# A change to a kernel

A Trainium2 kernel in Tile. Each change is traced through the code before it is run; then its result is given, and at the end why.

## The reference

~~~python
import numpy as np
def setup_inputs():
    N, E, D = 512, 65536, 1024
    return {
        "features": np.random.randn(N, D).astype(np.float32),
        "src": np.random.randint(0, N, size=(E,)).astype(np.int64),
        "dst": np.random.randint(0, N, size=(E,)).astype(np.int64),
        "w": np.random.randn(D, D).astype(np.float32),
    }
def reference(features, src, dst, w):
    N, D = features.shape
    src_feat = features[src]
    msg = src_feat @ w
    out = np.zeros((N, D), dtype=np.float32)
    np.add.at(out, dst, msg)
    return out.astype(np.float32)
import numpy as _np_drawn
_drawn = setup_inputs
def setup_inputs():
    _np_drawn.random.seed(125018694)
    return _drawn()
~~~

## The kernel

This version passes the check below.

~~~python
from contextlib import ExitStack
import concourse.bass as bass
import concourse.tile as tile
from concourse import bass_utils, mybir
from concourse._compat import with_exitstack
from concourse.masks import make_identity
F32 = mybir.dt.float32
F16 = mybir.dt.float16
BF16 = mybir.dt.bfloat16
F8 = mybir.dt.float8e5
I32 = mybir.dt.int32
I16 = mybir.dt.int16
Alu = mybir.AluOpType
Act = mybir.ActivationFunctionType
DR = mybir.MatmulPerfMode.DoubleRow
P = 128
N = 512
D = 1024
E = 65536
NT = E // P
NS = N // P
ND = D // P
LANES = 4
KR = 32
BK = 4
BT = LANES * BK
NB = NT // BT
GB = 2
WD, WS = 64, 32
NW = WS + WD
FAR = -(2.0 ** 32)
UNIT = 2.0 ** 14
ONE8_BF16 = 132 * 128 + 112
TURNED = ((0, 32), (32, 96))
SPREAD = ((128, 192), (320, 192))
NBT = sum(n for _, n in TURNED) // BT
def count_in_full(ctx, tc, sb, ring, psum, raw, f_sb, w_sb, ident, out):
    nc = tc.nc
    ft_sb = sb.tile([P, ND, NS, P], F16, name="ft_sb")
    h_sb = sb.tile([P, NS, D], F16, name="h_sb")
    for i in range(NS):
        ps = psum.tile([P, ND, P], F16, name="ft_ps", tag="bank")
        for m in range(ND):
            nc.tensor.transpose(ps[:, m, :], f_sb[:, i, m * P : (m + 1) * P], ident[:])
        nc.vector.tensor_copy(ft_sb[:, :, i, :], ps[:])
        for h in range(2):
            ps = psum.tile([P, 512], F32, name="h_ps", tag="bank")
            for m in range(ND):
                nc.tensor.matmul(
                    ps[:], ft_sb[:, m, i, :], w_sb[:, m, h * 512 : (h + 1) * 512], start=(m == 0), stop=(m == ND - 1)
                )
            nc.vector.tensor_copy(h_sb[:, i, h * 512 : (h + 1) * 512], ps[:])
    W = 4
    wide = sb.tile([P, N], I16, name="wide")
    nc.gpsimd.iota(wide[:], pattern=[[1, N]], base=0, channel_multiplier=0)
    zero = sb.tile([P, N], BF16, name="zero")
    nc.vector.memset(zero[:], 0.0)
    full = [psum.tile([P, N], F32, name=f"full{i}", tag="bank") for i in range(NS)]
    for i in range(NS):
        nc.tensor.matmul(full[i][:], zero[:, 0:P], zero[:], start=True, stop=False, skip_group_check=True)
    key = sb.tile([P, 2, W], I16, name="key")
    hot = sb.tile([P, 2, W, N], BF16, name="hot")
    with tc.For_i(0, NT, W) as t:
        nc.vector.tensor_copy(key[:, 0, :], raw[:, 1, bass.ds(t, W), 0])
        nc.vector.tensor_copy(key[:, 1, :], raw[:, 0, bass.ds(t, W), 0])
        for a in range(2):
            nc.vector.tensor_tensor(
                hot[:, a],
                wide[:].unsqueeze(1).broadcast_to([P, W, N]),
                key[:, a].unsqueeze(2).broadcast_to([P, W, N]),
                op=Alu.is_equal,
            )
        for u in range(W):
            for i in range(NS):
                nc.tensor.matmul(
                    full[i][:], hot[:, 0, u, 256 * (i // 2) + i % 2 : 256 * (i // 2) + 256 : 2], hot[:, 1, u, :],
                    start=False, stop=False, skip_group_check=True,
                )
    whole = sb.tile([P, N], I32, name="whole")
    part = sb.tile([P, N], I32, name="part")
    c16 = sb.tile([P, 2, NS, N], F16, name="c16")
    for i in range(NS):
        nc.tensor.matmul(full[i][:], zero[:, 0:P], zero[:], start=False, stop=True, skip_group_check=True)
        nc.vector.tensor_copy(whole[:], full[i][:])
        nc.vector.tensor_scalar(part[:], whole[:], 255, None, op0=Alu.bitwise_and)
        nc.vector.tensor_copy(c16[:, 0, i, :], part[:])
        nc.vector.tensor_scalar(part[:], whole[:], 8, None, op0=Alu.logical_shift_right)
        nc.vector.tensor_copy(c16[:, 1, i, :], part[:])
    for b in range(NS):
        o_sb = ring.tile([P, D], F32, name="o_full", tag="o_sb")
        for h in range(2):
            ps = [psum.tile([P, 512], F32, name=f"part_ps{a}", tag="bank") for a in range(2)]
            for a in range(2):
                for i in range(NS):
                    nc.tensor.matmul(
                        ps[a][:], c16[:, a, i, b * P : (b + 1) * P], h_sb[:, i, h * 512 : (h + 1) * 512],
                        start=(i == 0), stop=(i == NS - 1),
                    )
            o = o_sb[:, h * 512 : (h + 1) * 512]
            nc.vector.tensor_copy(o, ps[0][:])
            nc.vector.scalar_tensor_tensor(o, ps[1][:], 256.0, o, op0=Alu.mult, op1=Alu.add)
        nc.sync.dma_start(out[b * P : (b + 1) * P, :], o_sb[:])
@with_exitstack
def kernel_body(
    ctx: ExitStack,
    tc: tile.TileContext,
    features: bass.AP,
    src: bass.AP,
    dst: bass.AP,
    w: bass.AP,
    out: bass.AP,
):
    nc = tc.nc
    sb = ctx.enter_context(tc.tile_pool(name="sb", bufs=1))
    ring = ctx.enter_context(tc.tile_pool(name="ring", bufs=4))
    dram = ctx.enter_context(tc.tile_pool(name="dram", bufs=1, space=bass.MemoryType.DRAM))
    acc = ctx.enter_context(tc.tile_pool(name="acc", bufs=1, space=bass.MemoryType.PSUM))
    psum = ctx.enter_context(tc.tile_pool(name="psum", bufs=7, space=bass.MemoryType.PSUM))
    def bank(name, dtype=F32, cols=512):
        return psum.tile([P, cols], dtype, name=name, tag="bank")
    order = ExitStack()
    order.enter_context(tc.manual_schedule())
    v = nc.vector
    raw = sb.tile([P, 2, NT, 4], I16, name="raw")
    src_v = src.rearrange("(p j) -> p j", p=P)
    dst_v = dst.rearrange("(p j) -> p j", p=P)
    for lo, hi in ((0, 32), (32, 128), (128, NT)):
        nc.sync.dma_start(raw[:, 0, lo:hi], dst_v[:, lo:hi].bitcast(I16))
        nc.sync.dma_start(raw[:, 1, lo:hi], src_v[:, lo:hi].bitcast(I16))
    f_sb = sb.tile([P, NS, D], F16, name="f_sb")
    w_sb = sb.tile([P, ND, D], F16, name="w_sb")
    def load_f(a):
        nc.gpsimd.dma_start(
            f_sb[:, 2 * a : 2 * a + 2, :],
            features[256 * a : 256 * a + 256, :].rearrange("(p b) d -> p b d", b=2),
        )
    def load_w(h):
        nc.gpsimd.dma_start(
            w_sb[:, 4 * h : 4 * h + 4, :],
            w[512 * h : 512 * h + 512, :].rearrange("(m p) d -> p m d", p=P),
        )
    word = sb.tile([NW, 1], I16, name="word")
    nc.gpsimd.iota(word[:], pattern=[[0, 1]], base=0, channel_multiplier=1)
    ident = sb.tile([P, P], F16, name="ident")
    make_identity(nc, ident[:])
    identb = sb.tile([P, P], BF16, name="identb")
    nc.scalar.copy(identb[:], ident[:])
    ones = sb.tile([P, 1], F32, name="ones")
    nc.gpsimd.memset(ones[:], 1.0)
    row = sb.tile([P, 1], I32, name="row")
    nc.gpsimd.iota(row[:], pattern=[[0, 1]], base=0, channel_multiplier=1)
    blank = sb.tile([P, 512], BF16, name="blank")
    v.memset(blank[:], 0.0)
    junk = bank("junk")
    def warm(n):
        for _ in range(n):
            nc.tensor.matmul(junk[:], blank[:, 0:P], blank[:], start=True, stop=True)
    wkey = sb.tile([NW, 3], I16, name="wkey")
    codes = sb.tile([NW, LANES, KR], BF16, name="codes")
    v.memset(codes[:], 0.0)
    for j in range(3):
        v.tensor_scalar(wkey[:, j : j + 1], word[:], 2 * j, 3, op0=Alu.logical_shift_right, op1=Alu.bitwise_and)
    def rows4(x, n):
        return x.unsqueeze(1).broadcast_to([x.shape[0], LANES, n])
    def code(rows, first, step, n, keys, val):
        v.tensor_scalar(
            codes[rows, :, first : first + (n - 1) * step + 1 : step], rows4(keys, n),
            float(val), FAR, op0=Alu.not_equal, op1=Alu.mult,
        )
    def keep_code(c, name):
        o = sb.tile([P, NW], BF16, name=name)
        ps = psum.tile([P, NW], BF16, name="code_ps", tag="bank")
        nc.tensor.transpose(ps[:], c[:].rearrange("p a b -> p (a b)"), identb[0:NW, 0:NW])
        nc.scalar.copy(o[:], ps[:])
        return o
    dw, sw = slice(0, WD), slice(WD, NW)
    for k in range(4):
        code(dw, k, 8, 3, wkey[dw, :], k)
        code(sw, 4 + k, 8, 2, wkey[sw, 0:2], k)
        code(sw, 20 + k, 8, 1, wkey[sw, 2:3], k % 2)
        v.memset(codes[dw, :, 24 + k : 25 + k], 60.0 * 256.0 ** k)
    v.memset(codes[sw, :, 28:29], 1.0)
    warm(6)
    code_t = keep_code(codes, "code_t")
    warm(4)
    wbit = sb.tile([NW, 6], I16, name="wbit")
    codes2 = sb.tile([NW, LANES, KR], BF16, name="codes2")
    shift = sb.tile([P, 1], I32, name="shift")
    mask = sb.tile([P, 1], I32, name="mask")
    tmp = sb.tile([P, 1], I32, name="tmp")
    def spread_codes():
        v.memset(codes2[:], 0.0)
        for j in range(6):
            v.tensor_scalar(wbit[:, j : j + 1], word[:], j, 1, op0=Alu.logical_shift_right, op1=Alu.bitwise_and)
        for rows, r, n in ((dw, 0, 6), (sw, 12, 5)):
            v.tensor_scalar(codes2[rows, :, r : r + n], rows4(wbit[rows, 0:n], n), -FAR, FAR, op0=Alu.mult, op1=Alu.add)
            v.tensor_scalar(codes2[rows, :, r + 6 : r + 6 + n], rows4(wbit[rows, 0:n], n), FAR, None, op0=Alu.mult)
        v.memset(codes2[dw, :, 30:31], 1.0)
        v.memset(codes2[sw, :, 31:32], 1.0)
        v.tensor_scalar(row[:], row[:], KR - 1, None, op0=Alu.bitwise_and)
        v.tensor_scalar(tmp[:], row[:], 12.0, 12.0, op0=Alu.is_ge, op1=Alu.mult)
        v.tensor_tensor(shift[:], tmp[:], row[:], op=Alu.subtract)
        v.tensor_scalar(shift[:], shift[:], 14.0, 0.0, op0=Alu.add, op1=Alu.max)
        v.tensor_scalar(tmp[:], row[:], 30.0, -16385.0, op0=Alu.is_ge, op1=Alu.mult)
        v.tensor_scalar(mask[:], tmp[:], 16384.0, None, op0=Alu.add)
    spread_codes()
    x16 = sb.tile([P, 2, NT], I16, name="x16")
    odd = sb.tile([P, 2, NT], I16, name="odd")
    top = sb.tile([P, NT], I16, name="top")
    byte = sb.tile([P, NT], BF16, name="byte")
    todo = []
    def do(n):
        while n and todo:
            op = todo.pop(0)
            if callable(op):
                op()
                n -= 1
    def need(mark):
        while mark in todo:
            op = todo.pop(0)
            if callable(op):
                op()
    def bits(o, x, sh, m):
        todo.append(lambda: v.tensor_scalar(o, x, sh, m, op0=Alu.logical_shift_right, op1=Alu.bitwise_and))
    def mac(o, a, s, b):
        todo.append(lambda: v.scalar_tensor_tensor(o, a, s, b, op0=Alu.mult, op1=Alu.add))
    def lin(o, a, s, b):
        todo.append(lambda: v.tensor_scalar(o, a, float(s), float(b), op0=Alu.mult, op1=Alu.add))
    def source_byte(c):
        bits(odd[:, :, c], x16[:, :, c], 0, 1)
        bits(top[:, c], x16[:, 1, c], 8, 1)
        mac(top[:, c], top[:, c], 2.0, odd[:, 1, c])
        mac(top[:, c], odd[:, 0, c], 4.0, top[:, c])
        lin(byte[:, c], top[:, c], 12, 4)
    NTT = NBT * BT
    dig = sb.tile([P, 4, 2, NTT], I16, name="dig")
    feat = sb.tile([P, NTT // BK, KR, BK], BF16, name="feat")
    def prep_turned(lo, n):
        c = slice(lo, lo + n)
        g = slice(lo // BK, (lo + n) // BK)
        def by4(x):
            return x.rearrange("p (g t) -> p g t", t=BK)
        def hot4(k):
            todo.append(lambda: v.tensor_scalar(
                feat[:, g, k : KR : 4, :].rearrange("p g j t -> p j g t"),
                dig[:, :, :, c].rearrange("p j a (g t) -> p (j a) g t", t=BK),
                float(k), None, op0=Alu.is_equal))
        todo.append(lambda: v.tensor_copy(x16[:, :, c], raw[:, :, c, 0]))
        for j in range(3):
            bits(dig[:, j, :, c], x16[:, :, c], 3 + 2 * j, 3)
        bits(dig[:, 3, :, c], x16[:, :, c], 1, 3)
        bits(odd[:, :, c], x16[:, :, c], 0, 1)
        bits(top[:, c], x16[:, 1, c], 8, 1)
        hot4(0)
        mac(top[:, c], top[:, c], 2.0, odd[:, 1, c])
        hot4(1)
        mac(top[:, c], odd[:, 0, c], 4.0, top[:, c])
        hot4(2)
        lin(byte[:, c], top[:, c], 12, 4)
        hot4(3)
        mac(feat[:].bitcast(I16)[:, g, 28, :], by4(dig[:, 3, 1, c]), 1024.0, by4(byte[:].bitcast(I16)[:, c]))
        todo.append(("turned", lo))
    ftile = [None] * (NBT // GB)
    def transpose_feat(q):
        ps = psum.tile([P, GB, BK, P], BF16, name="feat_ps", tag="bank")
        for a in range(GB):
            lanes = slice((q * GB + a) * LANES, (q * GB + a + 1) * LANES)
            for k in range(BK):
                nc.tensor.transpose(
                    ps[:, a, k, :], feat[:, lanes, :, k].rearrange("p l r -> p (l r)"), identb[:]
                )
        ftile[q] = ring.tile([P, GB, BK, P], BF16, name="featT", tag="featT")
        return ps
    def keep_feat(q, ps):
        if q == 0:
            nc.scalar.copy(ftile[q][:, 0], ps[:, 0])
            nc.scalar.copy(ftile[q][:, 1], ps[:, 1])
        else:
            nc.scalar.copy(ftile[q][:], ps[:])
    spread = []
    def prep_spread(lo, n):
        c = slice(lo, lo + n)
        kp = sb.tile([P, 4, n], I16, name=f"kp{lo}")
        key = sb.tile([P, 2, n], I16, name=f"key{lo}")
        pos = sb.tile([P, 2, n], I16, name=f"pos{lo}")
        scr = dram.tile([4, P, n], I16, name=f"scr{lo}")
        rows = sb.tile([P, KR * n], I16, name=f"rows{lo}")
        spread.append((rows, n))
        todo.append(lambda: v.tensor_copy(x16[:, :, c], raw[:, :, c, 0]))
        bits(key[:], x16[:, :, c], 3, 63)
        lin(kp[:, 0:2, :], key[:], -63, 64 * 63)
        todo.append(lambda: nc.sync.dma_start(scr[0:2].rearrange("a p n -> p a n"), kp[:, 0:2, :]))
        bits(pos[:], x16[:, :, c], 1, 3)
        lin(kp[:, 2, :], pos[:, 0, :], 1024, ONE8_BF16)
        source_byte(c)
        mac(kp[:, 3, :], pos[:, 1, :], 1024.0, byte[:].bitcast(I16)[:, c])
        def send():
            nc.gpsimd.dma_start(scr[2:4].rearrange("a p n -> p a n"), kp[:, 2:4, :])
            for a, r0, r1 in ((0, 0, 12), (1, 12, 30)):
                for l in range(LANES):
                    line = scr[a : a + 1, KR * l : KR * l + KR, :].rearrange("a p n -> a (p n)")
                    nc.sync.dma_start(rows[KR * l + r0 : KR * l + r1, :], line.broadcast_to([r1 - r0, KR * n]))
            for l in range(LANES):
                nc.gpsimd.dma_start(
                    rows[KR * l + 30 : KR * l + 32, :], scr[2:4, KR * l : KR * l + KR, :].rearrange("a p n -> a (p n)")
                )
        todo.append(send)
        todo.append(("spread", lo))
    def place(b):
        b -= NBT
        for rows, n in spread:
            if b < n // BT:
                return rows, b * BK * P
            b -= n // BT
    def mask_rows(b):
        rows, c = place(b)
        r = rows[:, c : c + BK * P]
        v.tensor_scalar(r, r, shift[:], mask[:], op0=Alu.logical_shift_left, op1=Alu.bitwise_and)
    hot = [None] * NB
    def score(b):
        ps = [psum.tile([P, BK, NW], F32, name=f"score{l}", tag="bank", padded_shape=[P, BK, 128]) for l in range(LANES)]
        if b < NBT:
            t, cd = ftile[b // GB][:, b % GB].rearrange("p k e -> p (k e)"), code_t
        else:
            rows, c = place(b)
            t, cd = rows[:, c : c + BK * P].bitcast(BF16), code_s
        for k in range(BK):
            for l in range(LANES):
                r = slice(KR * l, KR * l + KR)
                nc.tensor.matmul(ps[l][:, k, :], t[r, k * P : (k + 1) * P], cd[r, :], start=True, stop=True)
        return ps
    def clip(b, ps):
        hot[b] = [ring.tile([P, BK, NW], I32, name=f"hot{l}", tag="hot", bufs=16) for l in range(LANES)]
        for l in range(LANES):
            if l % 2 == 0 or (b % 4 == 1 and l == 3) or b < 2:
                nc.scalar.activation(hot[b][l][:], ps[l][:], Act.Relu)
            else:
                v.tensor_scalar(hot[b][l][:], ps[l][:], 0.0, None, op0=Alu.max)
                do(2)
    cnt = acc.tile([P, 256], F32, name="cnt", tag="cnt", padded_shape=[P, 512])
    def count(b):
        for l in range(LANES):
            o8 = hot[b][l][:].rearrange("p k w -> p (k w)").bitcast(F8).rearrange("p (k c) -> p k c", k=BK)
            for k in range(0, BK, 2):
                nc.tensor.matmul(
                    cnt[:],
                    o8[:, k : k + 2, 4 * WD : 4 * NW],
                    o8[:, k : k + 2, 0 : 4 * WD],
                    start=(b == 0 and l == 0 and k == 0),
                    stop=(b == NB - 1 and l == LANES - 1 and k == BK - 2),
                    perf_mode=DR,
                )
    prep_turned(*TURNED[0])
    prep_turned(*TURNED[1])
    prep_spread(*SPREAD[0])
    prep_spread(*SPREAD[1])
    need(("turned", 0))
    keep_feat(0, transpose_feat(0))
    need(("turned", 32))
    AHEAD = 2
    for b in range(NB + AHEAD):
        if b == NBT - 2:
            code_s = keep_code(codes2, "code_s")
        ps = score(b) if b < NB else None
        nxt = b // GB + 1
        fps = None
        if b % GB == 0 and nxt < NBT // GB:
            fps = transpose_feat(nxt)
        if ps is not None:
            clip(b, ps)
        if b == 1:
            need(("spread", SPREAD[0][0]))
        if fps is not None:
            keep_feat(nxt, fps)
        if NBT <= b + 3 < NB:
            mask_rows(b + 3)
        if b >= AHEAD:
            count(b - AHEAD)
        if b == 14:
            go = sb.tile([1, 1], I16, name="go")
            nc.gpsimd.tensor_copy(go[:], x16[0:1, 0, NT - 1 : NT])
            load_f(0)
            load_f(1)
            load_w(0)
            load_w(1)
    v_i = sb.tile([P, 256], I32, name="v_i")
    v.tensor_scalar(v_i[:], cnt[:], UNIT, None, op0=Alu.mult)
    c_sb = sb.tile([P, NS, 2, 256], F16, name="c_sb")
    sums = sb.tile([P, 9], F32, name="sums")
    for i in range(NS):
        for j in range(2):
            k = 3 * i + 12 * j
            dig_i = sb.tile([P, 256], I32, name=f"dig{i}{j}")
            if k == 21:
                v.tensor_scalar(dig_i[:], v_i[:], k, None, op0=Alu.logical_shift_right)
            else:
                v.tensor_scalar(dig_i[:], v_i[:], k, 7, op0=Alu.logical_shift_right, op1=Alu.bitwise_and)
            nc.scalar.activation(
                c_sb[:, i, j, :], dig_i[:], Act.Copy, accum_out=sums[:, 2 * i + j : 2 * i + j + 1]
            )
    v.tensor_reduce(sums[:, 8:9], cnt[:], axis=mybir.AxisListType.X, op=Alu.max)
    v.tensor_scalar(sums[:, 8:9], sums[:, 8:9], 2.0**24 / UNIT, 2.0**20, op0=Alu.is_ge, op1=Alu.mult)
    rs = sb.tile([P, 1], F32, name="rs")
    v.tensor_reduce(rs[:], sums[:], axis=mybir.AxisListType.X, op=Alu.add)
    at_ps = [bank(f"at{m}") for m in range(ND - 1)]
    at_ps.append(acc.tile([P, 512], F32, name="at_last", tag="cnt"))
    for i in range(NS):
        for m in range(ND):
            nc.tensor.matmul(
                at_ps[m][:], f_sb[:, i, m * P : (m + 1) * P], c_sb[:, i].rearrange("p j c -> p (j c)"),
                start=(i == 0), stop=(i == NS - 1),
            )
    at_sb = sb.tile([P, ND, 2, 2, P], F16, name="at_sb")
    for m in range(ND):
        (v.tensor_copy if m % 2 else nc.scalar.copy)(at_sb[:, m].rearrange("p j b c -> p (j b c)"), at_ps[m][:])
    out_v = out.rearrange("(b p two) d -> two b p d", p=P, two=2)
    flag = sb.tile([1, 1], I32, name="flag")
    for n, (j, b) in enumerate(((0, 0), (0, 1), (1, 0), (1, 1))):
        o_sb = ring.tile([P, D], F32, name="o_sb", tag="o_sb")
        for h in range(2):
            c = slice(h * 512, h * 512 + 512)
            ps = bank("o_ps")
            for m in range(ND):
                nc.tensor.matmul(ps[:], at_sb[:, m, j, b, :], w_sb[:, m, c], start=(m == 0), stop=(m == ND - 1))
            (nc.scalar.copy if h == 0 else v.tensor_copy)(o_sb[:, c], ps[:])
            nc.sync.dma_start(out_v[j, b, :, c], o_sb[:, c])
        if n == 0:
            tot_ps = psum.tile([1, 1], F32, name="tot_ps", tag="bank", padded_shape=[P, 512])
            nc.tensor.matmul(tot_ps[:], rs[:], ones[:], start=True, stop=True)
            v.tensor_scalar(flag[:], tot_ps[:], float(E), None, op0=Alu.not_equal)
    order.close()
    over = nc.values_load(flag[0:1, 0:1], min_val=0, max_val=1)
    with tc.If(over > 0):
        count_in_full(ctx, tc, sb, ring, psum, raw, f_sb, w_sb, ident, out)
_INS = ['features', 'src', 'dst', 'w']
_OUTS = [((512, 1024), 'float32')]
def kernel(**inputs):
    import numpy as _np
    import concourse.bacc as _bacc
    import concourse.tile as _tile
    from concourse import mybir as _mybir
    from concourse.bass_utils import run_bass_kernel_spmd as _run
    nc = _bacc.Bacc("TRN2", target_bir_lowering=False, num_devices=1)
    arrays, args = {}, []
    for name in _INS:
        a = _np.ascontiguousarray(inputs[name])
        if a.dtype.kind in "iu":
            a = a.astype(_np.int64)
        arrays[f"in_{name}_dram"] = a
        args.append(nc.dram_tensor(f"in_{name}_dram", a.shape, _mybir.dt.from_np(a.dtype), kind="ExternalInput").ap())
    for i, (shape, dtype) in enumerate(_OUTS):
        dt = _mybir.dt.from_np(_np.dtype(dtype))
        args.append(nc.dram_tensor(f"out_{i}_dram", shape, dt, kind="ExternalOutput").ap())
    with _tile.TileContext(nc) as tc:
        kernel_body(tc, *args)
    r = _run(nc, [arrays], core_ids=[0])
    got = tuple(r.results[0][f"out_{i}_dram"] for i in range(len(_OUTS)))
    return got[0]
~~~

## The check

Each version is built for the chip and then run in the instruction-level simulator with its race detector on. The run must end, and the outputs must be finite and agree with the reference within bounds. A version can fail by a data race, a semaphore race, a deadlock, NaN or inf, wrong values, a read of memory that it has not written, or a refusal by the build. The simulator fills memory that was never written with NaN and refuses most reads of bytes that still belong to an earlier tile. Tile gives a tile its slot at its first write; tiles of one tag take their slots in the order in which the code first writes them, while other ready work may be reordered; a deadlock over slots is found when the kernel is built.

## Change 1, to the kernel above

~~~diff
--- before.py
+++ after.py
@@ -22,18 +22,16 @@
 ND = D // P
 LANES = 4
 KR = 32
+KU = 29
 BK = 4
 BT = LANES * BK
 NB = NT // BT
-GB = 2
+NG = NT // LANES
 WD, WS = 64, 32
 NW = WS + WD
 FAR = -(2.0 ** 32)
 UNIT = 2.0 ** 14
-ONE8_BF16 = 132 * 128 + 112
-TURNED = ((0, 32), (32, 96))
-SPREAD = ((128, 192), (320, 192))
-NBT = sum(n for _, n in TURNED) // BT
+CHUNKS = (32, 64, 96, 160, 160)
 def count_in_full(ctx, tc, sb, ring, psum, raw, f_sb, w_sb, ident, out):
     nc = tc.nc
     ft_sb = sb.tile([P, ND, NS, P], F16, name="ft_sb")
@@ -50,6 +48,17 @@
                     ps[:], ft_sb[:, m, i, :], w_sb[:, m, h * 512 : (h + 1) * 512], start=(m == 0), stop=(m == ND - 1)
                 )
             nc.vector.tensor_copy(h_sb[:, i, h * 512 : (h + 1) * 512], ps[:])
+    keys = sb.tile([P, 2, NT], I16, name="keys")
+    low = sb.tile([P, NT], I16, name="low")
+    nc.vector.tensor_copy(keys[:, 1, :], raw[:, 0, :, 0])
+    nc.vector.tensor_copy(low[:], raw[:, 1, :, 0])
+    nc.vector.tensor_scalar(keys[:, 0, :], low[:], 384, None, op0=Alu.bitwise_and)
+    nc.vector.tensor_scalar(low[:], low[:], 127, None, op0=Alu.bitwise_and)
+    half = sb.tile([P, 2, NT], I16, name="half")
+    nc.vector.tensor_scalar(half[:, 0, :], low[:], 1, None, op0=Alu.logical_shift_right)
+    nc.vector.tensor_scalar(half[:, 1, :], low[:], 1, 6, op0=Alu.bitwise_and, op1=Alu.logical_shift_left)
+    for a in range(2):
+        nc.vector.tensor_tensor(keys[:, 0, :], keys[:, 0, :], half[:, a, :], op=Alu.add)
     W = 4
     wide = sb.tile([P, N], I16, name="wide")
     nc.gpsimd.iota(wide[:], pattern=[[1, N]], base=0, channel_multiplier=0)
@@ -61,8 +70,8 @@
     key = sb.tile([P, 2, W], I16, name="key")
     hot = sb.tile([P, 2, W, N], BF16, name="hot")
     with tc.For_i(0, NT, W) as t:
-        nc.vector.tensor_copy(key[:, 0, :], raw[:, 1, bass.ds(t, W), 0])
-        nc.vector.tensor_copy(key[:, 1, :], raw[:, 0, bass.ds(t, W), 0])
+        nc.vector.tensor_copy(key[:, 0, :], keys[:, 0, bass.ds(t, W)])
+        nc.vector.tensor_copy(key[:, 1, :], keys[:, 1, bass.ds(t, W)])
         for a in range(2):
             nc.vector.tensor_tensor(
                 hot[:, a],
@@ -73,7 +82,7 @@
         for u in range(W):
             for i in range(NS):
                 nc.tensor.matmul(
-                    full[i][:], hot[:, 0, u, 256 * (i // 2) + i % 2 : 256 * (i // 2) + 256 : 2], hot[:, 1, u, :],
+                    full[i][:], hot[:, 0, u, i * P : (i + 1) * P], hot[:, 1, u, :],
                     start=False, stop=False, skip_group_check=True,
                 )
     whole = sb.tile([P, N], I32, name="whole")
@@ -113,7 +122,6 @@
     nc = tc.nc
     sb = ctx.enter_context(tc.tile_pool(name="sb", bufs=1))
     ring = ctx.enter_context(tc.tile_pool(name="ring", bufs=4))
-    dram = ctx.enter_context(tc.tile_pool(name="dram", bufs=1, space=bass.MemoryType.DRAM))
     acc = ctx.enter_context(tc.tile_pool(name="acc", bufs=1, space=bass.MemoryType.PSUM))
     psum = ctx.enter_context(tc.tile_pool(name="psum", bufs=7, space=bass.MemoryType.PSUM))
     def bank(name, dtype=F32, cols=512):
@@ -131,212 +139,129 @@
     w_sb = sb.tile([P, ND, D], F16, name="w_sb")
     def load_f(a):
         nc.gpsimd.dma_start(
-            f_sb[:, 2 * a : 2 * a + 2, :],
-            features[256 * a : 256 * a + 256, :].rearrange("(p b) d -> p b d", b=2),
+            f_sb[64 * a : 64 * a + 64], features.rearrange("(i q a) d -> a q i d", i=NS, a=2)[a]
         )
     def load_w(h):
         nc.gpsimd.dma_start(
             w_sb[:, 4 * h : 4 * h + 4, :],
             w[512 * h : 512 * h + 512, :].rearrange("(m p) d -> p m d", p=P),
         )
-    word = sb.tile([NW, 1], I16, name="word")
-    nc.gpsimd.iota(word[:], pattern=[[0, 1]], base=0, channel_multiplier=1)
+    lane_row = sb.tile([P, 1], I16, name="lane_row")
+    nc.gpsimd.iota(lane_row[:], pattern=[[0, 1]], base=0, channel_multiplier=1)
     ident = sb.tile([P, P], F16, name="ident")
     make_identity(nc, ident[:])
-    identb = sb.tile([P, P], BF16, name="identb")
-    nc.scalar.copy(identb[:], ident[:])
     ones = sb.tile([P, 1], F32, name="ones")
     nc.gpsimd.memset(ones[:], 1.0)
-    row = sb.tile([P, 1], I32, name="row")
-    nc.gpsimd.iota(row[:], pattern=[[0, 1]], base=0, channel_multiplier=1)
+    feats = [sb.tile([P, max(CHUNKS) // BK, KR, BK], BF16, name=f"feat{a}") for a in range(2)]
+    for a in range(2):
+        nc.gpsimd.memset(feats[a][:, :, KU:KR, :], 0.0)
     blank = sb.tile([P, 512], BF16, name="blank")
     v.memset(blank[:], 0.0)
     junk = bank("junk")
     def warm(n):
         for _ in range(n):
             nc.tensor.matmul(junk[:], blank[:, 0:P], blank[:], start=True, stop=True)
-    wkey = sb.tile([NW, 3], I16, name="wkey")
-    codes = sb.tile([NW, LANES, KR], BF16, name="codes")
+    wkey = sb.tile([P, 3, 3], I16, name="wkey")
+    codes = sb.tile([P, 3, KR], BF16, name="codes")
+    code_t = sb.tile([P, 3, KR], BF16, name="code_t")
     v.memset(codes[:], 0.0)
-    for j in range(3):
-        v.tensor_scalar(wkey[:, j : j + 1], word[:], 2 * j, 3, op0=Alu.logical_shift_right, op1=Alu.bitwise_and)
-    def rows4(x, n):
-        return x.unsqueeze(1).broadcast_to([x.shape[0], LANES, n])
-    def code(rows, first, step, n, keys, val):
+    for j in range(2):
         v.tensor_scalar(
-            codes[rows, :, first : first + (n - 1) * step + 1 : step], rows4(keys, n),
-            float(val), FAR, op0=Alu.not_equal, op1=Alu.mult,
+            wkey[:, :, j], lane_row[:].broadcast_to([P, 3]), 2 * j, 3,
+            op0=Alu.logical_shift_right, op1=Alu.bitwise_and,
         )
-    def keep_code(c, name):
-        o = sb.tile([P, NW], BF16, name=name)
-        ps = psum.tile([P, NW], BF16, name="code_ps", tag="bank")
-        nc.tensor.transpose(ps[:], c[:].rearrange("p a b -> p (a b)"), identb[0:NW, 0:NW])
-        nc.scalar.copy(o[:], ps[:])
-        return o
-    dw, sw = slice(0, WD), slice(WD, NW)
+    v.tensor_scalar(wkey[:, 0, 2:3], lane_row[:], 4, 1, op0=Alu.logical_shift_right, op1=Alu.bitwise_and)
+    v.tensor_scalar(wkey[:, 1, 2:3], wkey[:, 0, 2:3], 2.0, None, op0=Alu.add)
+    v.tensor_copy(wkey[:, 2, 2:3], wkey[:, 0, 2:3])
+    def code(o, keys, k):
+        v.tensor_scalar(o, keys, float(k), FAR, op0=Alu.not_equal, op1=Alu.mult)
     for k in range(4):
-        code(dw, k, 8, 3, wkey[dw, :], k)
-        code(sw, 4 + k, 8, 2, wkey[sw, 0:2], k)
-        code(sw, 20 + k, 8, 1, wkey[sw, 2:3], k % 2)
-        v.memset(codes[dw, :, 24 + k : 25 + k], 60.0 * 256.0 ** k)
-    v.memset(codes[sw, :, 28:29], 1.0)
-    warm(6)
-    code_t = keep_code(codes, "code_t")
-    warm(4)
-    wbit = sb.tile([NW, 6], I16, name="wbit")
-    codes2 = sb.tile([NW, LANES, KR], BF16, name="codes2")
-    shift = sb.tile([P, 1], I32, name="shift")
-    mask = sb.tile([P, 1], I32, name="mask")
-    tmp = sb.tile([P, 1], I32, name="tmp")
-    def spread_codes():
-        v.memset(codes2[:], 0.0)
-        for j in range(6):
-            v.tensor_scalar(wbit[:, j : j + 1], word[:], j, 1, op0=Alu.logical_shift_right, op1=Alu.bitwise_and)
-        for rows, r, n in ((dw, 0, 6), (sw, 12, 5)):
-            v.tensor_scalar(codes2[rows, :, r : r + n], rows4(wbit[rows, 0:n], n), -FAR, FAR, op0=Alu.mult, op1=Alu.add)
-            v.tensor_scalar(codes2[rows, :, r + 6 : r + 6 + n], rows4(wbit[rows, 0:n], n), FAR, None, op0=Alu.mult)
-        v.memset(codes2[dw, :, 30:31], 1.0)
-        v.memset(codes2[sw, :, 31:32], 1.0)
-        v.tensor_scalar(row[:], row[:], KR - 1, None, op0=Alu.bitwise_and)
-        v.tensor_scalar(tmp[:], row[:], 12.0, 12.0, op0=Alu.is_ge, op1=Alu.mult)
-        v.tensor_tensor(shift[:], tmp[:], row[:], op=Alu.subtract)
-        v.tensor_scalar(shift[:], shift[:], 14.0, 0.0, op0=Alu.add, op1=Alu.max)
-        v.tensor_scalar(tmp[:], row[:], 30.0, -16385.0, op0=Alu.is_ge, op1=Alu.mult)
-        v.tensor_scalar(mask[:], tmp[:], 16384.0, None, op0=Alu.add)
-    spread_codes()
+        code(codes[:, 0:2, k : k + 17 : 8], wkey[:, 0:2, :], k)
+        code(codes[:, 2, 4 + k : 13 + k : 8], wkey[:, 2, 0:2], k)
+        code(codes[:, 2, 20 + k : 21 + k], wkey[:, 2, 2:3], k % 2)
+        v.memset(codes[:, 0:2, 24 + k : 25 + k], 60.0 * 256.0 ** k)
+    v.memset(codes[:, 2, 28:29], 1.0)
+    v.transpose(code_t[:].rearrange("p g w -> p (g w)"), codes[:].rearrange("p g r -> p (g r)"))
+    warm(10)
     x16 = sb.tile([P, 2, NT], I16, name="x16")
-    odd = sb.tile([P, 2, NT], I16, name="odd")
-    top = sb.tile([P, NT], I16, name="top")
+    odd = sb.tile([P, NT], I16, name="odd")
+    field = sb.tile([P, NT], I16, name="field")
     byte = sb.tile([P, NT], BF16, name="byte")
     todo = []
-    def do(n):
-        while n and todo:
-            op = todo.pop(0)
-            if callable(op):
-                op()
-                n -= 1
-    def need(mark):
-        while mark in todo:
-            op = todo.pop(0)
-            if callable(op):
-                op()
-    def bits(o, x, sh, m):
-        todo.append(lambda: v.tensor_scalar(o, x, sh, m, op0=Alu.logical_shift_right, op1=Alu.bitwise_and))
-    def mac(o, a, s, b):
-        todo.append(lambda: v.scalar_tensor_tensor(o, a, s, b, op0=Alu.mult, op1=Alu.add))
-    def lin(o, a, s, b):
-        todo.append(lambda: v.tensor_scalar(o, a, float(s), float(b), op0=Alu.mult, op1=Alu.add))
-    def source_byte(c):
-        bits(odd[:, :, c], x16[:, :, c], 0, 1)
-        bits(top[:, c], x16[:, 1, c], 8, 1)
-        mac(top[:, c], top[:, c], 2.0, odd[:, 1, c])
-        mac(top[:, c], odd[:, 0, c], 4.0, top[:, c])
-        lin(byte[:, c], top[:, c], 12, 4)
-    NTT = NBT * BT
-    dig = sb.tile([P, 4, 2, NTT], I16, name="dig")
-    feat = sb.tile([P, NTT // BK, KR, BK], BF16, name="feat")
-    def prep_turned(lo, n):
+    ready = [0]
+    credit = [0.0]
+    def do():
+        op, ns, z = todo.pop(0)
+        op()
+        credit[0] -= ns
+        ready[0] = z or ready[0]
+    def spend(ns):
+        credit[0] += ns
+        while todo and credit[0] >= todo[0][1]:
+            do()
+    def need(z):
+        while ready[0] < z:
+            do()
+            credit[0] = max(credit[0], 0.0)
+    def then(op, n, rate, z=None):
+        todo.append((op, 70 + n * rate, z))
+    def bits(o, x, sh, m, n):
+        then(lambda: v.tensor_scalar(o, x, sh, m, op0=Alu.logical_shift_right, op1=Alu.bitwise_and), n, 0.26)
+    def mac(o, a, s, b, n):
+        then(lambda: v.scalar_tensor_tensor(o, a, s, b, op0=Alu.mult, op1=Alu.add), n, 1.04)
+    dig = sb.tile([P, 4, 2, NT], I16, name="dig")
+    rows = sb.tile([P, NG, P], BF16, name="rows")
+    def prep(a, lo, n):
         c = slice(lo, lo + n)
-        g = slice(lo // BK, (lo + n) // BK)
+        z = (lo + n) // BK
+        feat = feats[a % 2][:, 0 : n // BK]
         def by4(x):
             return x.rearrange("p (g t) -> p g t", t=BK)
         def hot4(k):
-            todo.append(lambda: v.tensor_scalar(
-                feat[:, g, k : KR : 4, :].rearrange("p g j t -> p j g t"),
-                dig[:, :, :, c].rearrange("p j a (g t) -> p (j a) g t", t=BK),
-                float(k), None, op0=Alu.is_equal))
-        todo.append(lambda: v.tensor_copy(x16[:, :, c], raw[:, :, c, 0]))
-        for j in range(3):
-            bits(dig[:, j, :, c], x16[:, :, c], 3 + 2 * j, 3)
-        bits(dig[:, 3, :, c], x16[:, :, c], 1, 3)
-        bits(odd[:, :, c], x16[:, :, c], 0, 1)
-        bits(top[:, c], x16[:, 1, c], 8, 1)
-        hot4(0)
-        mac(top[:, c], top[:, c], 2.0, odd[:, 1, c])
-        hot4(1)
-        mac(top[:, c], odd[:, 0, c], 4.0, top[:, c])
-        hot4(2)
-        lin(byte[:, c], top[:, c], 12, 4)
-        hot4(3)
-        mac(feat[:].bitcast(I16)[:, g, 28, :], by4(dig[:, 3, 1, c]), 1024.0, by4(byte[:].bitcast(I16)[:, c]))
-        todo.append(("turned", lo))
-    ftile = [None] * (NBT // GB)
-    def transpose_feat(q):
-        ps = psum.tile([P, GB, BK, P], BF16, name="feat_ps", tag="bank")
-        for a in range(GB):
-            lanes = slice((q * GB + a) * LANES, (q * GB + a + 1) * LANES)
-            for k in range(BK):
-                nc.tensor.transpose(
-                    ps[:, a, k, :], feat[:, lanes, :, k].rearrange("p l r -> p (l r)"), identb[:]
-                )
-        ftile[q] = ring.tile([P, GB, BK, P], BF16, name="featT", tag="featT")
-        return ps
-    def keep_feat(q, ps):
-        if q == 0:
-            nc.scalar.copy(ftile[q][:, 0], ps[:, 0])
-            nc.scalar.copy(ftile[q][:, 1], ps[:, 1])
-        else:
-            nc.scalar.copy(ftile[q][:], ps[:])
-    spread = []
-    def prep_spread(lo, n):
-        c = slice(lo, lo + n)
-        kp = sb.tile([P, 4, n], I16, name=f"kp{lo}")
-        key = sb.tile([P, 2, n], I16, name=f"key{lo}")
-        pos = sb.tile([P, 2, n], I16, name=f"pos{lo}")
-        scr = dram.tile([4, P, n], I16, name=f"scr{lo}")
-        rows = sb.tile([P, KR * n], I16, name=f"rows{lo}")
-        spread.append((rows, n))
-        todo.append(lambda: v.tensor_copy(x16[:, :, c], raw[:, :, c, 0]))
-        bits(key[:], x16[:, :, c], 3, 63)
-        lin(kp[:, 0:2, :], key[:], -63, 64 * 63)
-        todo.append(lambda: nc.sync.dma_start(scr[0:2].rearrange("a p n -> p a n"), kp[:, 0:2, :]))
-        bits(pos[:], x16[:, :, c], 1, 3)
-        lin(kp[:, 2, :], pos[:, 0, :], 1024, ONE8_BF16)
-        source_byte(c)
-        mac(kp[:, 3, :], pos[:, 1, :], 1024.0, byte[:].bitcast(I16)[:, c])
-        def send():
-            nc.gpsimd.dma_start(scr[2:4].rearrange("a p n -> p a n"), kp[:, 2:4, :])
-            for a, r0, r1 in ((0, 0, 12), (1, 12, 30)):
-                for l in range(LANES):
-                    line = scr[a : a + 1, KR * l : KR * l + KR, :].rearrange("a p n -> a (p n)")
-                    nc.sync.dma_start(rows[KR * l + r0 : KR * l + r1, :], line.broadcast_to([r1 - r0, KR * n]))
-            for l in range(LANES):
-                nc.gpsimd.dma_start(
-                    rows[KR * l + 30 : KR * l + 32, :], scr[2:4, KR * l : KR * l + KR, :].rearrange("a p n -> a (p n)")
-                )
-        todo.append(send)
-        todo.append(("spread", lo))
-    def place(b):
-        b -= NBT
-        for rows, n in spread:
-            if b < n // BT:
-                return rows, b * BK * P
-            b -= n // BT
-    def mask_rows(b):
-        rows, c = place(b)
-        r = rows[:, c : c + BK * P]
-        v.tensor_scalar(r, r, shift[:], mask[:], op0=Alu.logical_shift_left, op1=Alu.bitwise_and)
+            then(lambda: v.tensor_scalar(
+                feat[:, :, k : k + 25 : 4, :].rearrange("p g j t -> p j g t"),
+                dig[:].rearrange("p j a c -> p (j a) c")[:, 0:7, c].rearrange("p j (g t) -> p j g t", t=BK),
+                float(k), None, op0=Alu.is_equal), 7 * n, 0.26)
+        then(lambda: v.tensor_copy(x16[:, :, c], raw[:, :, c, 0]), 2 * n, 1.04)
+        x, xd, xs = x16[:, :, c], x16[:, 0, c], x16[:, 1, c]
+        bits(field[:, c], xs, 7, 3, n)
+        bits(odd[:, c], xd, 0, 1, n)
+        bits(dig[:, 0, :, c], x, 3, 3, 2 * n)
+        mac(field[:, c], odd[:, c], 4.0, field[:, c], n)
+        bits(dig[:, 1, :, c], x, 5, 3, 2 * n)
+        then(lambda: v.tensor_scalar(byte[:, c], field[:, c], 12.0, 4.0, op0=Alu.mult, op1=Alu.add), n, 0.26)
+        bits(dig[:, 2, 0, c], xd, 7, 3, n)
+        bits(dig[:, 2, 1, c], xs, 0, 1, n)
+        bits(dig[:, 3, :, c], x, 1, 3, 2 * n)
+        for k in range(4):
+            hot4(k)
+        mac(feat.bitcast(I16)[:, :, 28, :], by4(dig[:, 3, 1, c]), 1024.0, by4(byte[:].bitcast(I16)[:, c]), n)
+        def turn(g0, g1):
+            then(lambda: v.transpose(
+                rows[:, g0:g1, :].rearrange("p g e -> p (g e)").bitcast(I32),
+                feat[:, g0 - lo // BK : g1 - lo // BK].rearrange("p g r t -> p (g r t)").bitcast(I32)
+                .rearrange("p (g r t) -> p g t r", r=KR, t=2),
+            ), 16 * 4 * (g1 - g0), 1.04, g1)
+        for g0 in range(lo // BK, z, 8):
+            turn(g0, min(g0 + 8, z))
     hot = [None] * NB
     def score(b):
         ps = [psum.tile([P, BK, NW], F32, name=f"score{l}", tag="bank", padded_shape=[P, BK, 128]) for l in range(LANES)]
-        if b < NBT:
-            t, cd = ftile[b // GB][:, b % GB].rearrange("p k e -> p (k e)"), code_t
-        else:
-            rows, c = place(b)
-            t, cd = rows[:, c : c + BK * P].bitcast(BF16), code_s
         for k in range(BK):
             for l in range(LANES):
-                r = slice(KR * l, KR * l + KR)
-                nc.tensor.matmul(ps[l][:, k, :], t[r, k * P : (k + 1) * P], cd[r, :], start=True, stop=True)
+                r = slice(KR * l, KR * l + KU)
+                nc.tensor.matmul(
+                    ps[l][:, k, :], rows[r, b * BK + k, :], code_t[r].rearrange("r g w -> r (g w)"), start=True, stop=True
+                )
         return ps
     def clip(b, ps):
         hot[b] = [ring.tile([P, BK, NW], I32, name=f"hot{l}", tag="hot", bufs=16) for l in range(LANES)]
         for l in range(LANES):
-            if l % 2 == 0 or (b % 4 == 1 and l == 3) or b < 2:
+            if l in (() if b < 6 else (1, )):
+                v.tensor_scalar(hot[b][l][:], ps[l][:], 0.0, None, op0=Alu.max)
+            else:
                 nc.scalar.activation(hot[b][l][:], ps[l][:], Act.Relu)
-            else:
-                v.tensor_scalar(hot[b][l][:], ps[l][:], 0.0, None, op0=Alu.max)
-                do(2)
+        spend((1400 if b < 6 else 800))
     cnt = acc.tile([P, 256], F32, name="cnt", tag="cnt", padded_shape=[P, 512])
     def count(b):
         for l in range(LANES):
@@ -350,35 +275,18 @@
                     stop=(b == NB - 1 and l == LANES - 1 and k == BK - 2),
                     perf_mode=DR,
                 )
-    prep_turned(*TURNED[0])
-    prep_turned(*TURNED[1])
-    prep_spread(*SPREAD[0])
-    prep_spread(*SPREAD[1])
-    need(("turned", 0))
-    keep_feat(0, transpose_feat(0))
-    need(("turned", 32))
+    for a, n in enumerate(CHUNKS):
+        prep(a, sum(CHUNKS[:a]), n)
     AHEAD = 2
     for b in range(NB + AHEAD):
-        if b == NBT - 2:
-            code_s = keep_code(codes2, "code_s")
-        ps = score(b) if b < NB else None
-        nxt = b // GB + 1
-        fps = None
-        if b % GB == 0 and nxt < NBT // GB:
-            fps = transpose_feat(nxt)
-        if ps is not None:
-            clip(b, ps)
-        if b == 1:
-            need(("spread", SPREAD[0][0]))
-        if fps is not None:
-            keep_feat(nxt, fps)
-        if NBT <= b + 3 < NB:
-            mask_rows(b + 3)
+        if b < NB:
+            need((b + 1) * BK)
+            clip(b, score(b))
         if b >= AHEAD:
             count(b - AHEAD)
         if b == 14:
             go = sb.tile([1, 1], I16, name="go")
-            nc.gpsimd.tensor_copy(go[:], x16[0:1, 0, NT - 1 : NT])
+            nc.gpsimd.tensor_copy(go[:], x16[0:1, 0, ready[0] * BK - 1 : ready[0] * BK])
             load_f(0)
             load_f(1)
             load_w(0)
~~~

### Trace

1. The diff, in its order.
 - Constants: `KU = 29`, `NG = 128`, `CHUNKS = (32, 64, 96, 160, 160)`, sum 512. GB, TURNED, SPREAD and NBT go.
 - `count_in_full`: new `keys`, `low`, `half`; key reads move to `keys`; the lhsT slice becomes `i*P:(i+1)*P`.
 - The DRAM pool goes. `load_f` writes 64 partitions per half.
 - `lane_row` replaces `word`; `identb` and `row` go; `feats` has two tiles, with rows 29..31 memset by GpSimd.
 - `codes` and `code_t` are [P,3,32], turned by `v.transpose`.
 - The `todo` queue gets costs; `rows` is [P,128,128] BF16, filled by DVE transposes viewed as I32.
 - `score` uses 29 rows per lane; `clip` redistributes engines; the main loop calls `need`.
 - The `go` index depends on `ready[0]`.

2. Source mapping. The output view `(b p two)` is untouched and concerns w's product rows, which are destinations. The counts have PSUM partition = `o8[..., 256:384]`, 32 source words × 4 bytes = 128 rows, and columns = 64 destination words × 4 bytes = 256. Does `load_f` match the new source bits? A source word is now s bits 3,4 (`dig0`), 5,6 (`dig1`), and bit 0 (`dig[:,2,1]`). Position within the word is bits 1,2. Partition is 4*word + pos.
 Word w = d0 + 4*d1 + 16*bit0, so the partition is 64*bit0 + 16*(bits 5,6) + 4*(bits 3,4) + (bits 1,2) = 64*(s&1) + ((s>>1)&63). Bits 7,8 form i.
 `features.rearrange("(i q a) d -> a q i d", i=4, a=2)[a]` gives s = i*128 + q*2 + a, written to partition 64a+q. This agrees.

3. The digit field. `field` = s bits 7,8 plus 4*(dst bit 0). `byte` = 12*field + 4. The old `top` was 2*s8 + s0 + 4*d0, so the i index occupied the same two bits. The scale therefore stays 3*i + 12*j, matching `k = 3 * i + 12 * j`.

4. Destination mapping. Word bits are dst 3..8, position is dst bits 1,2, and dst bit 0 is j. Column = 4*word + pos = dst>>1, and the output is two*1 + 2*(128b+p). This agrees and is unchanged.

5. Fallback keys. `keys[:,0]` = (s&384) + (low>>1) + ((low&1)<<6), which is i*128 + 64*s0 + bits 1..6. The lhsT slice i*P then selects chunk i in the partition order of f_sb. `h_sb` is built from `f_sb[:, i]`, so it is consistent. The add on int16 values below 512 is exact. Its in-place output has identical addresses. The `half` instruction uses bitwise_and then a shift of 1-bit values, both bit operations. Space for the three tiles is 2048+1024+2048 bytes.

6. Codes layout. `codes[:, g, r]`, partition p: within each 32-partition quadrant the transpose works on 32×32 blocks. Input free size is 96, so block g columns r move to partition r, column w = p%32, at block g. Thus `code_t[32l + r, g, w]` = codes[32l + w, g, r]. Words 0..31 are g 0, 32..63 are g 1, and source words are g 2; total 96 = NW. `wkey` from `lane_row` 0..127: j=0 takes bits 0,1; j=1 bits 2,3; key 2 is bit 4. In quadrant l, p = 32l + w, and bits 0..4 are w for every l. `wkey[:,1,2:3]` adds 2 for bit 5. Correct.
 Does every partition of `wkey[:,2,2:3]` get written? Yes, by the copy. `lane_row[:].broadcast_to([P,3])` and output `wkey[:, :, j]` are both [P,3].

7. Code values. `codes[:,0:2,k:k+17:8]` addresses r = k, k+8, k+16 with keys [P,2,3]: shapes match. Row r = 8j + k. The feature `feat[:, :, k:k+25:4]` addresses r = k, k+4,...,k+24, seven rows, with dig flattened (j a): rows 8j + 4a + k. For a=0, j=0..2: destination rows k, k+8, k+16. For a=1, j=0,1: 4+k, 12+k, matching `4+k:13+k:8`. For j=2, a=1: 20+k against source bit 0, matching `code(... 20+k, k % 2)`. When k=2 or 3, key k%2 matches, yet feature digit 2 or 3 never occurs because `dig[:,2,1]` is 0 or 1. When k=0 or 1, the key is exact. Row 24+k is j=3, a=0, the destination position, with 60·256^k. Slice end k+25 ≤ 28 excludes row 28. Row 28 is the mac: 1024*pos + byte bits.
 For k=3, `20+k:21+k` is 23, inside 32. Codes for g 0,1 at rows 4..7, 12..15, 20..23 and 28 remain zero, and g 2 at 24..27 remains zero.

8. Are `code`'s scores unaffected by the unequal flag? A mismatch adds FAR, relu gives 0; destination score is 60·256^k, source score is the BF16 from row 28 with 256^pos. Byte bits: byte = 12*field+4 as BF16 is written by the ALU to a BF16 tile as a value, for field 0..7: 4,16,28,...,88, each exact in 8 bits. Adding 1024 = 8<<7 to the bits multiplies by 2^8 per pos. This is unchanged from the old mac.

9. The feature transposes. `feats` element (g, r, t), BF16; as I32 two t values form one word, t' in 0,1. View `(g r t) -> g t r` with r=32 gives blocks indexed (g, t') of 32 columns r. The 32×32 block transpose moves (partition 32l+e, r) to (partition 32l+r, column e), as 4-byte words of two events. Destination `rows[:, g0:g1, :]` as I32 has 64 words per g: block (g,t') takes words 32t'..+32, that is BF16 columns 64t' + 2e + (t&1). So each g holds 4 t × 32 e = 128 events for lane l. Each row slot g carries for lane l 128 distinct events. All r share the same permutation, so a matmul with 128 columns as M is correct. Over 4 lanes × 128 groups × 128 = 65536 events: complete. Rows 29..31 of a block are transposed zeros. `rows[r,...]` only uses 29 rows.
 Legality: does the 4-byte DVE transpose permit a 3-D input and a flat output? Input is `(g r t)` split as [P, g, 2, 32] while the output is [P, g*64]. Element counts are 8*64 = 512 on both. Dimension numbers differ: 4-D input against 2-D output. Whether the builder compares shapes is not printed; the Trainium skill does not say. The count 16*4*(g1-g0) equals the 64 words per g.

10. Shared `feats[a % 2]`: chunk 2 rewrites feats[0] after chunk 0's turns in the queue, same engine, FIFO, with Tile tracking the tile history. Chunk 2 hot4 follows chunk 1's turns. GpSimd's memset covers rows 29..31 of all 40 groups before any turn. Every row read by turn (0..31) is written: 0..27 by hot4, 28 by mac, 29..31 by the memset. The view `feats[a][:, :, KU:KR, :]` spans everything.
 dig columns `[:,0:7,c]`: (j a) for j=3,a=0 is index 6, included. `dig[:,3,1]` goes to mac only. All are written for each c before hot4.

11. Is `manual_schedule` a deadlock risk? In-order emission: `need((b+1)*4)` runs turns before score b. First: need(4) pops chunk 0 until ready=8. Chunk 1: 64/4=16 gives z=24; chunk 2 gives z=48; chunk 3: 88; chunk 4: 128. At b=31, need(128) is met by the last turn. Turn slots: 48..88 is five steps of 8. No popped empty list. `credit` spending never skips items.
 `z or ready[0]` keeps the maximum, since g1 rises.

12. PSUM tags. Seven banks: score takes 4 per b, with `junk` ahead. `code_ps` and `feat_ps` are gone, so pressure falls. Bank conflict of four row tiles: each lane writes its own tile. Row slices start at 32l with 29 rows, a K of 29, legal by start partition 0/32/64/96. The hot ring of 16 holds 4 batches; count(b-2) follows clip b, so at clip(b) the slots of b-4 are needed, already counted at iteration b-2.

13. `go` reads `x16[0:1, 0, ready*4-1]` at b=14. ready ≥ 60 there, since need(60) has run; chunk 3 ends at column 352 and z steps 56,64. `ready` = 64 gives index 255, inside chunk 3 (192..351), written by the chunk-wide copy. More credit only raises it to turned groups. The read is of written bytes.

14. Space per partition: `feats` 2 × 40·32·4·2 = 20480; `rows` 32768; `dig` 8192; `raw` 4096; the old rows tiles (24576) and feat (8192) and kp go. Growth is about 25 KiB. In sum: f_sb 8 KiB, w_sb 16, rows 32, feats 20, dig 8, raw 4, x16/odd/field/byte 5, hot ring 16×1536=24, o_sb rings 16, digit tiles 8 plus v_i 1, c_sb 4, at_sb 8, blank/ident/identity 2; about 156 KiB. The fallback adds ft_sb 8, h_sb 8, wide/zero 2, hot 8, key, whole/part 4, c16 8, new 5: 43 KiB. Total about 199 KiB against ≈208.

15. That margin is large enough to be in doubt, so add bytes. raw 4096, f_sb 8192, w_sb 16384, ident 256, feats 20480, blank 1024, x16 2048, odd/field/byte 3072, dig 8192, rows 32768, v_i 1024, c_sb 4096, dig_i 8×1024=8192, at_sb 8192: 118016. Small tiles: `codes`/`code_t` 384 and about ten small ones, under 1.5 KiB. hot 24576, o_sb 4×4096=16384: 158976. featT's ring is gone. Fallback: 8192+8192+1024+1024+8192+2048+2048+8192+2048+1024+2048 = 44032. Sum 203008 plus 1.5 KiB ≈ 204.5 KB, that is ≈200 KiB. Eight KiB remain.

16. Removed waits. The DRAM scratch round trip went with its DMAs, and every new transfer is on-chip through tracked tiles. `load_f` now writes two partition halves, both before the at matmuls. `features` source is [64, 4, 1024] and destination f_sb[64a:64a+64] is [64,4,1024]; the FP32-to-F16 cast is issued from gpsimd, the only queue the Trainium skill (DMA: Bandwidth & Descriptors) allows for it.

17. NaN through the I32 view: does transposing bits as int32 convert through fp32? The VectorE skill page says compute is fp32 with integers exact only below 2^24, but a transpose goes through the reshape block. A BF16 pair as int32 can exceed 2^24, so an ALU conversion could corrupt low bits. The transpose is data movement; the Trainium skill does not state a conversion for it. This is the open point.

18. Weighing. Index mapping, written bytes, slots and space all close. The riskiest new access is the I32 transpose of `feats` into `rows`; it closes by the `p g t r` view, which lines up each 32-column block, and by the memset of `KU:KR`. Remaining doubt lies in shape acceptance and bit-exactness of that transpose. The forecast is a pass.

Verdict before the run: it passes the check (chance of passing: 77 in 100).

### Result

The version passed the check. It also gave the right result on a Trainium2 chip.

## Why change 1 passed

A near version read memory that it had not written, or went out of bounds:

~~~text
RuntimeError: Attempt to read data for sbuf tensor rows_132 (id: 21) accessed memory that's uninitialized
~~~

From that version to this one (the hunks that bear on the fault; 10 others are left out):

~~~diff
--- before.py
+++ after.py
@@ -171,54 +185,62 @@
     warm(10)
     x16 = sb.tile([P, 2, NT], I16, name="x16")
-    odd = sb.tile([P, 2, NT], I16, name="odd")
-    top = sb.tile([P, NT], I16, name="top")
+    odd = sb.tile([P, NT], I16, name="odd")
+    field = sb.tile([P, NT], I16, name="field")
     byte = sb.tile([P, NT], BF16, name="byte")
     todo = []
-    def do(n):
-        while n and todo:
-            op = todo.pop(0)
-            if callable(op):
-                op()
-                n -= 1
-    def bits(o, x, sh, m):
-        todo.append(lambda: v.tensor_scalar(o, x, sh, m, op0=Alu.logical_shift_right, op1=Alu.bitwise_and))
-    def mac(o, a, s, b):
-        todo.append(lambda: v.scalar_tensor_tensor(o, a, s, b, op0=Alu.mult, op1=Alu.add))
-    def lin(o, a, s, b):
-        todo.append(lambda: v.tensor_scalar(o, a, float(s), float(b), op0=Alu.mult, op1=Alu.add))
+    ready = [0]
+    credit = [0.0]
+    def do():
+        op, ns, z = todo.pop(0)
+        op()
+        credit[0] -= ns
+        ready[0] = z or ready[0]
+    def spend(ns):
+        credit[0] += ns
+        while todo and credit[0] >= todo[0][1]:
+            do()
+    def need(z):
+        while ready[0] < z:
+            do()
+            credit[0] = max(credit[0], 0.0)
+    def then(op, n, rate, z=None):
+        todo.append((op, 70 + n * rate, z))
+    def bits(o, x, sh, m, n):
+        then(lambda: v.tensor_scalar(o, x, sh, m, op0=Alu.logical_shift_right, op1=Alu.bitwise_and), n, 0.26)
+    def mac(o, a, s, b, n):
+        then(lambda: v.scalar_tensor_tensor(o, a, s, b, op0=Alu.mult, op1=Alu.add), n, 1.04)
     dig = sb.tile([P, 4, 2, NT], I16, name="dig")
     rows = sb.tile([P, NG, P], BF16, name="rows")
-    def prep(lo, n):
+    def prep(a, lo, n):
         c = slice(lo, lo + n)
         z = (lo + n) // BK
-        feat = ring.tile([P, n // BK, KR, BK], BF16, name="feat", tag="feat", bufs=2, padded_shape=[P, max(CHUNKS) // BK, KR, BK])
+        feat = feats[a % 2][:, 0 : n // BK]
         def by4(x):
             return x.rearrange("p (g t) -> p g t", t=BK)
         def hot4(k):
-            todo.append(lambda: v.tensor_scalar(
-                feat[:, :, k : KR : 4, :].rearrange("p g j t -> p j g t"),
-                dig[:, :, :, c].rearrange("p j a (g t) -> p (j a) g t", t=BK),
-                float(k), None, op0=Alu.is_equal))
-        todo.append(lambda: v.tensor_copy(x16[:, :, c], raw[:, :, c, 0]))
-        for j in range(3):
-            bits(dig[:, j, :, c], x16[:, :, c], 3 + 2 * j, 3)
-        bits(dig[:, 3, :, c], x16[:, :, c], 1, 3)
-        bits(odd[:, :, c], x16[:, :, c], 0, 1)
-        bits(top[:, c], x16[:, 1, c], 8, 1)
-        hot4(0)
-        mac(top[:, c], top[:, c], 2.0, odd[:, 1, c])
-        hot4(1)
-        mac(top[:, c], odd[:, 0, c], 4.0, top[:, c])
-        hot4(2)
-        lin(byte[:, c], top[:, c], 12, 4)
-        hot4(3)
-        mac(feat[:].bitcast(I16)[:, :, 28, :], by4(dig[:, 3, 1, c]), 1024.0, by4(byte[:].bitcast(I16)[:, c]))
+            then(lambda: v.tensor_scalar(
+                feat[:, :, k : k + 25 : 4, :].rearrange("p g j t -> p j g t"),
+                dig[:].rearrange("p j a c -> p (j a) c")[:, 0:7, c].rearrange("p j (g t) -> p j g t", t=BK),
+                float(k), None, op0=Alu.is_equal), 7 * n, 0.26)
+        then(lambda: v.tensor_copy(x16[:, :, c], raw[:, :, c, 0]), 2 * n, 1.04)
+        x, xd, xs = x16[:, :, c], x16[:, 0, c], x16[:, 1, c]
+        bits(field[:, c], xs, 7, 3, n)
+        bits(odd[:, c], xd, 0, 1, n)
+        bits(dig[:, 0, :, c], x, 3, 3, 2 * n)
+        mac(field[:, c], odd[:, c], 4.0, field[:, c], n)
+        bits(dig[:, 1, :, c], x, 5, 3, 2 * n)
+        then(lambda: v.tensor_scalar(byte[:, c], field[:, c], 12.0, 4.0, op0=Alu.mult, op1=Alu.add), n, 0.26)
+        bits(dig[:, 2, 0, c], xd, 7, 3, n)
+        bits(dig[:, 2, 1, c], xs, 0, 1, n)
+        bits(dig[:, 3, :, c], x, 1, 3, 2 * n)
+        for k in range(4):
+            hot4(k)
+        mac(feat.bitcast(I16)[:, :, 28, :], by4(dig[:, 3, 1, c]), 1024.0, by4(byte[:].bitcast(I16)[:, c]), n)
         def turn(g0, g1):
-            todo.append(lambda: v.transpose(
+            then(lambda: v.transpose(
                 rows[:, g0:g1, :].rearrange("p g e -> p (g e)").bitcast(I32),
                 feat[:, g0 - lo // BK : g1 - lo // BK].rearrange("p g r t -> p (g r t)").bitcast(I32)
                 .rearrange("p (g r t) -> p g t r", r=KR, t=2),
-            ))
-            todo.append(g1)
+            ), 16 * 4 * (g1 - g0), 1.04, g1)
         for g0 in range(lo // BK, z, 8):
             turn(g0, min(g0 + 8, z))
@@ -254,13 +276,6 @@
                     perf_mode=DR,
                 )
-    lo = 0
-    for n in CHUNKS:
-        prep(lo, n)
-        lo += n
-    def need(z):
-        while any(not callable(op) and op <= z for op in todo):
-            op = todo.pop(0)
-            if callable(op):
-                op()
+    for a, n in enumerate(CHUNKS):
+        prep(a, sum(CHUNKS[:a]), n)
     AHEAD = 2
     for b in range(NB + AHEAD):
~~~

The easiest place to break was `score(0)` reading `rows` before any `turn` writes it. Tile orders only writes that the code has issued, and these transposes sit in a Python list until they are popped.

`need((b + 1) * BK)` asks for 4 groups at b = 0. The first `turn` covers 8 groups. In this version `while ready[0] < z:` keeps calling `do()`, and `ready[0] = z or ready[0]` moves to 8 only after the transpose is issued. The write to `rows[:, 0:8, :]` therefore precedes the first matmul. At b = 31, `need(128)` reaches the last turn.

The near version looped on `any(not callable(op) and op <= z for op in todo)`. Its first marker was 8, so `need(4)` found none at or below 4 and popped nothing. No `do(2)` had run before `score(0)` either, so the matmul read an unwritten `rows`. The message names `rows_132`; `score(0)` as the reader is likely. Its old `hot4` wrote all 32 feature rows, so the new memset and `KU` do not explain that failure.

The rule comes from the code and the message: stop on groups produced, not on markers at or below the request. The transpose's mapping also holds, as the check and the chip run show.

The trace in hindsight. The forecast was right. Step 11 decided it: "need(4) pops chunk 0 until ready=8". False: step 14, "Growth is about 25 KiB"; counting the removed featT ring and smaller tiles, it is about 10 KiB, or about 15 KiB with the fallback's additions. Steps 14 and 15 give `raw` as 4 KiB and "raw 4096"; [P, 2, 512, 4] in I16 is 8192 bytes. Step 15's "118016" is therefore 122112, its "203008" is 207104, and "Eight KiB remain" becomes about 4 KiB under 208 KiB. The result settles the open doubts of steps 9 and 17: the I32 transpose builds with those shapes and keeps the BF16 pairs intact.

To carry over. When deferred instructions are issued in batches larger than one consumer step, run the first request by hand and confirm that the loop rounds up to the batch covering it, so the write is issued before the read.
